# A change to a kernel

A Trainium2 kernel in raw Bass. Each change is traced through the code before it is run; then its result is given, and at the end why.

## The inputs

From the reference program:

~~~python
D_MODEL = 1024
BATCH = 1
SEQ = 512
DEPTH = 2
N_A_LAYERS = DEPTH // 2
N_B_LAYERS = DEPTH - N_A_LAYERS
EPS = 1e-6
A_HEADS = 8
A_DK = 128
A_DV = 256
A_QK_W = A_HEADS * A_DK
A_V_W = A_HEADS * A_DV
A_CONV_CH = 2 * A_QK_W + A_V_W
A_IN_W = A_CONV_CH + A_V_W + 2 * A_HEADS
CONV_W = 4
CHUNK = 64
B_Q_HEADS = 32
B_KV_HEADS = 4
B_GROUP = B_Q_HEADS // B_KV_HEADS
B_HD = 64
B_W = B_Q_HEADS * B_HD
B_KV_W = B_KV_HEADS * B_HD
WINDOW = 128
BLOCK = 128
N_BUCKETS = 32
MAX_DIST = 128
N_MIXERS = 2
POOL_WINDOWS = (2, 4, 8, 16)
N_POOL_GROUPS = len(POOL_WINDOWS)
POOL_GROUP_DIM = D_MODEL // N_POOL_GROUPS
CONV_KERNEL = 31
D_FF = ((8 * D_MODEL // 3 + 255) // 256) * 256
RMS_EPS = 1e-6
LN_EPS = 1e-5
FFN_RESIDUAL_WEIGHT = 0.5
N_POOL_LAYERS = len(range(0, DEPTH, N_MIXERS))
N_CONV_LAYERS = len(range(1, DEPTH, N_MIXERS))
_drawn_inputs = setup_inputs
def setup_inputs(seed=0):
    out = dict(first_inputs(seed))
    for name, value in second_inputs(seed + 1).items():
        if name != "x":
            out[name + "_2"] = value
    return out
def setup_inputs(seed=0):
    import zlib
    import numpy as np
    out = dict(_drawn_inputs(seed))
    spreads = {}
    factors = {'a_norm': 2.756,
     'a_o_gain': 4.891,
     'kv_norm': 8.0,
     'k_gain': 8.0,
     'b_norm': 8.0,
     'b_q_gain': 8.0,
     'b_sinks': 64.0,
     'pool_b_2': 200.0,
     'conv_b_pw1_2': 200.0,
     'conv_b_dw_2': 200.0,
     'conv_ln_b_2': 200.0,
     'conv_b_pw2_2': 200.0,
     'norm_g_2': 8.0,
     'ffn_w_in_2': 4.272,
     'ffn_w_out_2': 4.262,
     'pool_w_2': 2.956,
     'pool_scale_2': 32.184,
     'conv_w_pw1_2': 35.339,
     'conv_w_dw_2': 35.662,
     'conv_ln_g_2': 64.0,
     'conv_w_pw2_2': 26.998}
    for name, (base, spread) in spreads.items():
        noise = np.random.default_rng([zlib.crc32(name.encode()), seed]).standard_normal(out[name].shape)
        drawn = base * np.exp(spread * noise) if base else spread * noise
        out[name] = __import__('jax').numpy.asarray(drawn.astype(out[name].dtype))
    for name, factor in factors.items():
        out[name] = (out[name] * factor).astype(out[name].dtype)
    return out
~~~

## The kernel

This version passes the check below. Parts that the changes do not touch are left out, as marked.

~~~python
import math
from contextlib import ExitStack
import numpy as np
import concourse.bass as bass
from concourse import mybir
F32 = mybir.dt.float32
F32R = mybir.dt.float32r
ACT = mybir.ActivationFunctionType
ALU = mybir.AluOpType
P = 128
D = 1024
T = 512
KC = D // P
TC = T // P
A_HEADS, A_DK, A_DV, TAPS = 8, 128, 256, 4
A_QK_W, A_V_W = A_HEADS * A_DK, A_HEADS * A_DV
A_Z0 = 2 * A_QK_W + A_V_W
A_AB0 = A_Z0 + A_V_W
A_PAIRS = A_HEADS // 2
B_HEADS, B_KV, B_HD = 32, 4, 64
B_W, B_KV_W = B_HEADS * B_HD, B_KV * B_HD
WINDOW = 128
BUCKETS, MAX_DIST = 32, 128
FF = 2816
# ... lines 25 to 31 stand in the diff
TILE = 2048
MASKED = -1e30
EPS, LN_EPS = 1e-6, 1e-5
A_BODY = "IIIIIIOO"
A_TILES = "IIII" + A_BODY * (A_PAIRS - 1) + "IIOO"
B_STEPS = B_HEADS // 4
B_TILES = "II" + "IIO" * (B_STEPS - 1) + "O"
FF_TILES = "II" + "IIO" * (FF_STEPS - 1) + "O"
TILES = A_TILES + "II" + B_TILES
# ... lines 41 to 50 left out
T_PW1 = len(TILES)
TILES += "I" * 8
T_PW2 = len(TILES)
# ... lines 54 to 57 left out
CHUNK_CREDIT, SPLIT_CREDIT, IN_CREDIT, OUT_CREDIT = 1, 2, 4, 8
def chunks_before(t):
    return sum(CHUNKS[k] for k in TILES[:t])
def in_before(t):
    return 2 * TILES[:t].count("I")
# ... lines 63 to 66 left out
def at(f, t, i, period):
    return f(t) if i is None else i * (f(t + period) - f(t)) + f(t)
class Marks:
    def __init__(self, sem, names):
        self.sem, self.names = sem, names
        self.n, self.pos, self.next = len(names), {x: k for k, x in enumerate(names)}, 0
# ... lines 73 to 83 left out
    def before(self, eng, name, i=0):
# ... lines 85 to 93 left out
PARAMS = {}
# ... lines 95 to 100 left out
        PARAMS[name] = row
# ... lines 102 to 105 left out
        PARAMS[name] = row
        row += n
_place()
def build(nc, x, a_norm, a_w_in, a_conv, a_A_log, a_dt_bias, a_o_gain, a_w_out, kv_norm, w_kv,
# ... lines 110 to 113 left out
    with ctx:
        def sb(name, shape, dt=F32, into=ctx):
            return into.enter_context(nc.sbuf_tensor(name, shape, dt))
        def sem(name):
            return ctx.enter_context(nc.semaphore(name))
# ... lines 119 to 126 left out
        cols = sb("cols", [P, 5 * P])
        ident = sb("ident", [P, P])
        ones = sb("ones", [P, P])
# ... lines 130 to 134 left out
        block_mask = sb("block_mask", [P, LEVELS + 1, BK])
        eps = sb("eps", [P, 4])
# ... lines 137 to 147 left out
        with ExitStack() as s:
            n_sq = sb("n_sq", [P, 2, T], into=s)
            n_sum = sb("n_sum", [P, T], into=s)
            n_rb = sb("n_rb", [P, T], into=s)
            n_rstd = sb("n_rstd", [P, T], into=s)
            n_h = sb("n_h", [P, 2, T], into=s)
        with ExitStack() as s:
            sb("below_setup", [P, NORM_COLS], into=s)
            param_rows = sb("param_rows", [P, 5, P], into=s)
            x_tok = sb("x_tok", [P, TC, D], into=s)
# ... lines 158 to 179 left out
        binv_T, binv = b_wide[:, 0, 0:8 * BK], b_wide[:, 0, 8 * BK:16 * BK]
        bprod = b_wide[:, 1, 0:8 * BK]
        hinv, hprod = masked[:, 0, 0:16 * BK], masked[:, 1, 0:16 * BK]
# ... lines 183 to 205 left out
            f_hid = sb("f_hid", [P, 2, T], into=s)
            pool_g = sb("pool_g", [P, 4, TC, 256], into=s)
            pool_bs = sb("pool_bs", [P, KC], into=s)
            sb("above_b", [P, B_COLS - 4 * T - 4 * TC * 256 - KC], into=s)
            band = sb("band", [P, 4, TC, P + 2 * POOL_PAD], into=s)
        with ExitStack() as s:
            sb("below_d", [P, NORM_COLS], into=s)
# ... lines 213 to 224 stand in the diff
        rel_scratch = nc.dram_tensor("rel_scratch", [B_HEADS, 3 * P], F32, kind="Internal").ap()
        rel_band = bass.AP(tensor=rel_scratch.tensor, offset=0, ap=[[3 * P, B_HEADS], [1, P], [1, 2 * P]])
        gate_scratch = nc.dram_tensor("gate_scratch", [2, A_HEADS, T], F32, kind="Internal").ap()
        gate_rows = [bass.AP(tensor=gate_scratch.tensor, offset=u * A_HEADS * T, ap=[[T, A_HEADS], [0, P], [1, T]])
                     for u in range(2)]
        ps = ctx.enter_context(nc.psum_tensor("ps", [P, 8, T], F32))
        raw_loaded = [sem("raw_loaded0"), sem("raw_loaded1")]
# ... lines 232 to 234 left out
        in_free = sem("in_free")
# ... lines 236 to 239 left out
        sq_ready, sum_ready, stat_ready = sem("sq_ready"), sem("sum_ready"), sem("stat_ready")
        root_ready, inv_ready, wide_ready, bcast_ready, rstd_ready = (
            sem("root_ready"), sem("inv_ready"), sem("wide_ready"), sem("bcast_ready"), sem("rstd_ready"))
        hf_ready, h_hi_ready, h_ready = sem("hf_ready"), sem("h_hi_ready"), sem("h_ready")
        x_loaded, rows_clear, rows_loaded, small_loaded = (
            sem("x_loaded"), sem("rows_clear"), sem("rows_loaded"), sem("small_loaded"))
        cols_ready, x_ready = sem("cols_ready"), sem("x_ready")
        setup_pe, rel_ready, rel_stored = sem("setup_pe"), sem("rel_ready"), sem("rel_stored")
        rel_chain = sem("rel_chain")
        gate_stored, gate_loaded = sem("gate_stored"), sem("gate_loaded")
        SMALL = 16 * 5
# ... lines 251 to 259 stand in the diff
        out_stored, y_ready, y_pe = sem("out_stored"), sem("y_ready"), sem("y_pe")
        def col(name, k):
            c = PARAMS[name] + k
            return cols[:, c:c + 1]
        def cols256(w, c):
            return w[:, c].rearrange("(k p) n -> p k n", p=P)
        def rows256(w, r):
            return w[r, :].rearrange("(k p) n -> p k n", p=P)
        def load(sp, t, src, i=None, period=0):
            sp.wait_ge(lo_done, at(lambda u: u - 2 + SPLIT_CREDIT + 1, t, i, period))
            n = 1024 if len(src.shape) == 3 and src.shape[1] == 2 else 256
            dst = w_raw[:, t % 2].rearrange("p (k n) -> p k n", n=n)
            sp.dma_start(dst, src).then_inc(raw_loaded[t % 2], 16)
        def round_tile(act, t, i=None, period=0):
            act.wait_ge(raw_loaded[t % 2], at(lambda u: 16 * (u // 2 + 1), t, i, period))
            if t >= 2 or i is not None:
                act.wait_ge(chunk_done, at(lambda u: chunks_before(u - 1) + CHUNK_CREDIT, t, i, period))
            nc.scalar.activation(w_hi[:, t % 2], w_raw[:, t % 2], ACT.Copy).then_inc(hi_done, 1)
        def split_tile(dve, t, i=None, period=0):
            dve.wait_ge(hi_done, at(lambda u: u + 1, t, i, period))
            nc.vector.tensor_tensor(w_lo[:, t % 2], w_raw[:, t % 2], w_hi[:, t % 2].bitcast(F32),
                                    ALU.subtract).then_inc(lo_done, 1)
        def arriving(pe, h_from, wh, wl, banks):
            for k in range(KC):
                pe.wait_ge(h_ready, h_from + k + 1)
                for c in range(2):
                    w, dst = slice(k * 256 + c * P, k * 256 + c * P + P), ps[:, banks[c]]
                    nc.tensor.matmul(dst, wh[:, w], h_hi[:, k], start=k == 0, stop=False)
                    nc.tensor.matmul(dst, wh[:, w], h_lo[:, k], start=False, stop=False)
                    ins = nc.tensor.matmul(dst, wl[:, w], h_hi[:, k], start=False, stop=k == KC - 1)
                    if k == KC - 1:
                        ins.then_inc(chunk_done, 1)
        def products(dst, terms):
            for k, (wh, wl, xh, xl) in enumerate(terms):
                last = k == len(terms) - 1
                nc.tensor.matmul(dst, wh, xh, start=(k == 0), stop=False)
                nc.tensor.matmul(dst, wh, xl, start=False, stop=False)
                m = nc.tensor.matmul(dst, wl, xh, start=False, stop=last)
            return m
        def pe_tile(pe, t, i=None, period=0, h_from=None, all_free=False, between=None):
            kind, slot = TILES[t], t % 2
            pe.wait_ge(lo_done, at(lambda u: u + 1 + SPLIT_CREDIT, t, i, period))
            wh, wl = w_hi[:, slot], w_lo[:, slot]
            if kind == "I":
                bank = 2 * ((in_before(t) // 2) % 2)
                pe.wait_ge(in_free, at(in_before, t, i, period) + (IN_CREDIT if all_free else IN_CREDIT - 2))
                if h_from is not None:
                    arriving(pe, h_from, wh, wl, (bank, bank + 1))
                    return
                for c in range(2):
                    terms = []
                    for k in range(KC):
                        w = slice(k * 256 + c * P, k * 256 + c * P + P)
                        terms.append((wh[:, w], wl[:, w], h_hi[:, k], h_lo[:, k]))
                    products(ps[:, bank + c], terms).then_inc(chunk_done, 1)
                    if c == 0 and between is not None:
                        between()
            else:
                pe.wait_ge(pair_ready, at(lambda u: pairs_before(u) + 1, t, i, period))
                buf = pairs_before(t) % 2
                for n in range(8):
                    pe.wait_ge(out_free, at(out_before, t, i, period) + (n - 4 + OUT_CREDIT + 1))
                    terms = []
                    for k in range(2):
                        w = slice(k * D + n * P, k * D + n * P + P)
                        terms.append((wh[:, w], wl[:, w], a_hi[:, buf, k], a_lo[:, buf, k]))
                    products(ps[:, 4 + n % 4], terms).then_inc(chunk_done, 1)
        def add_chunks(dve, t, ns, i=None, period=0, scale=1.0, bias=None, stat=None):
            for n in ns:
                dve.wait_ge(chunk_done, at(chunks_before, t, i, period) + (n + 1 + CHUNK_CREDIT))
                src = ps[:, 4 + n % 4]
                if bias is not None:
                    ins = nc.vector.scalar_tensor_tensor(xT[:, n], src, col(bias, n), xT[:, n], ALU.add, ALU.add)
                else:
                    ins = nc.vector.scalar_tensor_tensor(xT[:, n], src, scale, xT[:, n], ALU.mult, ALU.add)
                ins.then_inc(out_free, 1)
                if stat is not None and n >= 2:
                    dve_sum(dve, stat, n - 1)
        def wait_chunk(eng, t, c, i=None, period=0):
            eng.wait_ge(chunk_done, at(chunks_before, t, i, period) + (c + 1 + CHUNK_CREDIT))
        def out_added(eng, t, n):
            eng.wait_ge(out_free, out_before(t) + n + 1 + OUT_CREDIT)
        def in_all_free(eng, t, i=None, period=0):
            eng.wait_ge(in_free, at(in_before, t, i, period) + IN_CREDIT)
        def out_all_free(eng, t, i=None, period=0):
            eng.wait_ge(out_free, at(out_before, t, i, period) + OUT_CREDIT)
        def act_squares(act, m, ready, src=None):
            for n in range(KC):
                ready(act, n)
                if n >= 2:
                    act.wait_ge(sum_ready, 7 * m + n - 1)
                elif m and n == 1:
                    act.wait_ge(stat_ready, m)
                elif m:
                    act.wait_ge(sum_ready, 7 * m)
                nc.scalar.activation(n_sq[:, n % 2], (xT if src is None else src)[:, n], ACT.Square).then_inc(sq_ready, 1)
        def pe_sums(pe, m, t, bank=6):
            out_all_free(pe, t)
            pe.wait_ge(total_ready, m + 1 if m < LN_STAT else m)
            for c in range(TC):
                ins = nc.tensor.matmul(ps[:, bank, c:c + 1], n_sum[:, c * P:c * P + P], ones[:, 0:1], start=True, stop=True)
            ins.then_inc(stat_ready, 1)
        def pe_stat(pe, m, t):
            pe_sums(pe, m, t)
            pe_spread(pe, m)
        def pe_spread(pe, m):
            pe.wait_ge(wide_ready, SPREAD.index(m) + 1)
            for c in range(TC):
                ins = nc.tensor.matmul(ps[:, 7, c * P:c * P + P], n_rb[:, c * P:c * P + P], ident[:],
                                       start=True, stop=True)
            ins.then_inc(bcast_ready, 1)
        def act_root(act, m, e=0, bank=6):
# ... lines 372 to 378 stand in the diff
            dve.wait_ge(sq_ready, 8 * m + n + 1)
            if n > 1:
                dve.wait_ge(sum_ready, 7 * m + n)
# ... lines 382 to 388 stand in the diff
        def dve_widen(dve, m):
            dve_inverse(dve, m)
            dve.wait_ge(inv_ready, m + 1)
            nc.vector.tensor_copy(n_rb[:].rearrange("p (c q) -> p c q", q=P),
                                  tok[:, 4:8].rearrange("p (c o) -> p c o", o=1).to_broadcast([P, TC, P])
                                  ).then_inc(wide_ready, 1)
        def dve_copied(dve, m):
            dve.wait_ge(bcast_ready, SPREAD.index(m) + 1)
# ... lines 397 to 406 stand in the diff
            if meanwhile is not None:
                meanwhile(dve)
            if copied:
                dve_copied(dve, m)
            else:
                dve.wait_ge(bcast_ready, SPREAD.index(m) + 1)
        def dve_h(dve, m, q, gain, prev_tile=None):
            rstd = n_rstd[:] if m in COPIED else ps[:, 7]
            if prev_tile is not None:
                wait_chunk(dve, prev_tile, 1)
            for n in range(KC + 1):
# ... lines 418 to 422 left out
                if n >= 1:
                    dve.wait_ge(h_hi_ready, 8 * q + n)
                    nc.vector.tensor_tensor(h_lo[:, n - 1], n_h[:, (n - 1) % 2],
                                            h_hi[:, n - 1].bitcast(F32), ALU.subtract).then_inc(h_ready, 1)
        def act_h(act, q, after={}):
            for n in range(KC):
                act.wait_ge(hf_ready, 8 * SCALED.index(q) + n + 1)
                nc.scalar.activation(h_hi[:, n], n_h[:, n % 2], ACT.Copy).then_inc(h_hi_ready, 1)
                if n in after:
                    after[n]()
        def act_gained(act, m, q, t, gain, last=None):
            for n in range(KC):
                out_added(act, t, n)
                nc.scalar.activation(h_hi[:, n], xT[:, n], ACT.Copy, scale=col(*gain(n))).then_inc(h_hi_ready, 1)
                if n == KC - 1 and last is not None:
                    round_tile(act, last)
                if n >= 2:
                    act.wait_ge(sum_ready, 7 * m + n - 1)
                else:
                    act.wait_ge(stat_ready, m)
                nc.scalar.activation(n_sq[:, n % 2], xT[:, n], ACT.Square).then_inc(sq_ready, 1)
        def dve_gained(dve, q, gain, add):
            for n in range(KC + 1):
                if n < KC:
                    add(n)
                if n >= 1:
                    dve.wait_ge(h_hi_ready, 8 * q + n)
                    nc.vector.scalar_tensor_tensor(h_lo[:, n - 1], xT[:, n - 1], col(*gain(n - 1)),
                                                   h_hi[:, n - 1].bitcast(F32), ALU.mult, ALU.subtract
                                                   ).then_inc(h_ready, 1)
        def gp_sums(pool, m):
            pool.wait_ge(stat_ready, m)
            for n in range(1, KC):
                pool.wait_ge(sq_ready, 8 * m + n + 1)
                if n > 1:
                    pool.wait_ge(sum_ready, 7 * m + n)
                ins = nc.gpsimd.tensor_tensor(n_sum[:], n_sq[:, 0] if n == 1 else n_sum[:], n_sq[:, n % 2], ALU.add)
                if n < KC - 1:
                    ins.then_inc(sum_ready, 2 if n == 1 else 1)
                else:
                    ins.then_inc(total_ready, 1)
        NA = len(A_BODY)
        heads = (0, 1)
        lv = range(1, LEVELS)
        ROWS = [slice(BK * n, BK * n + BK) for n in range(4)]
# ... lines 468 to 592 left out
            gates_dve.done("be", v.tensor_tensor(g["beta_exp"][:], g["beta_exp"][:], g["beta"][:], ALU.mult))
# ... lines 594 to 597 left out
        def pe_filler(pe, tiles, i=None, period=0, h_from=None):
            def parts():
                for u in tiles:
                    pe.wait_ge(lo_done, at(lambda w: w + 1 + SPLIT_CREDIT, u, i, period))
                    wh, wl = w_hi[:, u % 2], w_lo[:, u % 2]
                    if h_from is not None and u == tiles[0]:
                        pe.wait_ge(in_free, in_before(u) + IN_CREDIT)
# ... lines 605 to 608 left out
                    for c in range(2):
                        pe.wait_ge(in_free, at(in_before, u, i, period) + (c - 1 + IN_CREDIT))
                        for k in range(KC):
                            w, dst = slice(k * 256 + c * P, k * 256 + c * P + P), ps[:, c]
# ... lines 613 to 760 left out
        def act_take_q(act, c, i):
# ... lines 762 to 770 left out
            nc.scalar.activation(conv_in[:, c % 2, TAPS - 1:], ps[:, c % 2], ACT.Copy).then_inc(in_free, 1)
# ... lines 772 to 796 left out
        def act_a(act, i):
            fn = nc.scalar.activation
            last = last_pair(i)
            def take_z(c):
                t, r, period = a_tile_at(c // 2, i)
                wait_chunk(act, t, c % 2, r, period)
                fn(z_gate[:, c], ps[:, c % 2], ACT.Copy).then_inc(in_free, 1)
# ... lines 804 to 815 left out
            for c in (2, 3, 0, 1):
                a_pe.wait(act, f"ss{c}", i)
                e, scale = (1, 1.0 / A_DK) if c < 2 else (2, 1.0 / 64)
# ... lines 819 to 825 left out
            for a in heads:
                a_gp.wait(act, f"msk{a}", i)
                for c in range(TC):
                    ins = fn(decay[:, a, c * P:c * P + P], masked[:, a, c * P:c * P + P], ACT.Exp,
                             bias=gate["neg_cum"][:, c, bass.ds(i * 2 + a, 1)])
# ... lines 831 to 880 left out
            for a in heads:
                for d in range(2):
                    a_dve.wait(act, f"gt{a}{d}", i)
                    fn(a_hi[:, a, d], z_gate[:, 2 * a + d], ACT.Copy).then_inc(a_hi_ready, 1)
# ... lines 885 to 895 left out
        def dve_pair(dve, t, src, i=None, period=0):
            buf = pairs_before(t) % 2
            for d in range(2):
                dve.wait_ge(a_hi_ready, at(lambda u: 2 * pairs_before(u), t, i, period) + (d + 1))
                ins = nc.vector.tensor_tensor(a_lo[:, buf, d], src[:, d], a_hi[:, buf, d].bitcast(F32), ALU.subtract)
            ins.then_inc(pair_ready, 1)
        def dve_tap(dve, c, j, i, n=None):
            v = nc.vector
            if j == 0:
# ... lines 905 to 908 left out
                dve.wait_ge(in_free, at(in_before, t, r, period) + (2 + IN_CREDIT))
            w = (0, 8)[c == 2] if c < 4 else 16 + c - 4
            step = 2 if c < 4 else 4
            for u in range(2):
                src = conv_in[:, u, j:j + T]
                row = PARAMS["a_conv"] + j * 32 + w + u
                tap = cols[:, row:row + 1] if n is not None else cols[:, bass.ds(i * step + (row + step), 1)]
                dst = qkv[:, c + u]
# ... lines 917 to 939 left out
        def dve_a(dve, i):
# ... lines 941 to 954 left out
            for c in (2, 3, 0, 1):
                a_act.wait(dve, f"rs{c}", i)
                dst = qn[:, c] if c < 2 else qkv[:, c]
# ... lines 958 to 1129 left out
        def act_kv(act):
            fn = nc.scalar.activation
            round_tile(act, T_KV + 1)
            for c in range(4):
                wait_chunk(act, T_KV + c // 2, c % 2)
                fn(kvf[:, c], ps[:, c], ACT.Copy).then_inc(in_free, 1)
                if c < 2:
                    act.wait_ge(in_free, in_before(T_KV) + c + 1 + IN_CREDIT)
# ... lines 1138 to 1201 left out
        def pe_b(pe, j, pp):
# ... lines 1203 to 1206 left out
            def scores(b):
# ... lines 1208 to 1213 left out
                else:
                    b_dve.wait(pe, f"add{b - 1}{pp}", j)
# ... lines 1216 to 1272 left out
        def act_q_take(act, c, t, i, j, pp):
            wait_chunk(act, t, c, i, NB)
            q_act.done(f"sq{c}{pp}", nc.scalar.activation(q_sq[:, c], ps[:, c], ACT.Square))
            nc.scalar.activation(q_cur[:, 1 - pp, c], ps[:, c], ACT.Copy).then_inc(in_free, 1)
        def act_z_take(act, c, t, i, pp):
            wait_chunk(act, t, c, i, NB)
            nc.scalar.activation(zb_gate[:, 1 - pp, c], ps[:, c], ACT.Silu).then_inc(in_free, 1)
# ... lines 1280 to 1286 left out
        def act_b(act, j, pp):
# ... lines 1288 to 1324 left out
            for c in range(2):
                b_dve.wait(act, f"gt{c}{pp}", j)
                fn(a_hi[:, pp, c], zb_gate[:, pp, c], ACT.Copy).then_inc(a_hi_ready, 1)
# ... lines 1328 to 1416 left out
        def ff_silu(act, t, c, i=None):
            act.wait_ge(in_free, at(in_before, t, i, 6) + (c + 1 + IN_CREDIT))
            nc.scalar.activation(f_gate[:, c], f_gate[:, c], ACT.Silu).then_inc(f_silu, 1)
        def gp_gated(pool, f, s, i=None):
            for c in range(2):
                pool.wait_ge(f_silu, f_count(f, s, c, i))
                nc.gpsimd.tensor_tensor(f_gate[:, c], f_gate[:, c], n_rstd[:], ALU.mult).then_inc(f_gated, 1)
# ... lines 1424 to 1428 left out
        def ff_round(act, f, t, i=None):
            for c in range(2):
                act.wait_ge(in_free, at(in_before, t, i, 6) + (c + 3 + IN_CREDIT))
                buf = a_buf(f, t)
                nc.scalar.activation(a_hi[:, buf, c], f_hid[:, c], ACT.Copy).then_inc(a_hi_ready, 1)
# ... lines 1434 to 1457 left out
        def ff_scale(dve, t, c, i=None):
            wait_chunk(dve, t, c, i, 6)
            nc.vector.tensor_tensor(f_gate[:, c], ps[:, c], n_rstd[:], ALU.mult).then_inc(in_free, 1)
        def ff_product(dve, f, t, s, i=None):
            n = pairs_before(a_tile(f, t))
            dve.wait_ge(pair_ready, n if i is None else i * 2 + n)
            for c in range(2):
                wait_chunk(dve, t + 1, c, i, 6)
                dve.wait_ge(f_gated, f_count(f, s, c, i))
                nc.vector.tensor_tensor(f_hid[:, c], f_gate[:, c], ps[:, 2 + c], ALU.mult).then_inc(in_free, 1)
        def ff_pair(dve, f, t, i=None):
            u = a_tile(f, t)
            base, buf = pairs_before(u), pairs_before(u) % 2
            for d in range(2):
                n = 2 * base + d + 1
                dve.wait_ge(a_hi_ready, n if i is None else i * 4 + n)
# ... lines 1474 to 1512 left out
        def gp_pool_consts(pool):
# ... lines 1514 to 1521 left out
            for g in range(4):
# ... lines 1523 to 1535 left out
                step(pool.affine_select(out=band[:, g], in_=band[:, g], compare_op=ALU.is_ge, fill=0.0,
                                        base=half - POOL_PAD - 1, pattern=[[0, TC], [1, width_]],
# ... lines 1538 to 1544 left out
        def pe_pool(pe, q):
            mm = nc.tensor.matmul
            wh, wl = w_hi[:, T_POOL % 2], w_lo[:, T_POOL % 2]
            def by_matrix(g):
# ... lines 1549 to 1551 left out
                for c in range(TC):
# ... lines 1553 to 1557 left out
                    ins = products(ps[:, POOL_BANK[g] + c // 2, (c % 2) * 256:(c % 2) * 256 + 256], terms)
                ins.then_inc(pool_g_made, 1)
            def pooled(g):
                pe.wait_ge(pool_g_out, (1, 3, 3, 4)[g])
                for n in (2 * g, 2 * g + 1):
                    pe.wait_ge(out_free, out_before(T_POOL) + (n - 4 + OUT_CREDIT + 1))
                    dst = ps[:, 4 + n % 4]
                    src = lambda c: pool_g[:, g, c, (n % 2) * P:(n % 2) * P + P]
                    for c in range(TC):
                        mm(dst[:, c * P:c * P + P], src(c), band[:, g, c, POOL_PAD:POOL_PAD + P],
                           start=c == 0, stop=False)
                    for c in range(TC):
                        if c:
                            ins = mm(dst[:, c * P - POOL_PAD:c * P], src(c), band[:, g, c, 0:POOL_PAD],
                               start=False, stop=c == TC - 1)
                        if c < TC - 1:
                            mm(dst[:, c * P + P:c * P + P + POOL_PAD], src(c), band[:, g, c, POOL_PAD + P:],
# ... lines 1575 to 1582 left out
            pe_sums(pe, POOL_STAT, T_POOL, bank=4)
# ... lines 1584 to 1589 left out
        def act_pool_out(act, g):
            act.wait_ge(pool_g_made, g + 1)
            act.wait_ge(inv_ready, POOL_STAT + 1)
            for c in range(TC):
                b = POOL_BANK[g] + c // 2
                ins = nc.scalar.activation(pool_g[:, g, c], ps[:, b, (c % 2) * 256:(c % 2) * 256 + 256],
                                           ACT.Copy, scale=tok[:, 4 + c:5 + c])
            ins.then_inc(pool_g_out, 1)
        def act_pool(act, q):
            act_root(act, POOL_STAT, bank=4)
            for g in range(4):
                act_pool_out(act, g)
                for n in (2 * g, 2 * g + 1):
                    act.wait_ge(pool_step, 1)
                    act.wait_ge(h_ready, 8 * q + n + 1)
                    nc.scalar.activation(xT[:, n], xT[:, n], ACT.Identity, bias=pool_bs[:, n:n + 1]).then_inc(pool_biased, 1)
        def dve_pool(dve, q, gain):
            v = nc.vector
            b, c = PARAMS["pool_b"], PARAMS["pool_scale"]
            v.tensor_tensor(pool_bs[:], cols[:, b:b + KC], cols[:, c:c + KC], ALU.mult).then_inc(pool_step, 1)
            dve_inverse(dve, POOL_STAT)
            split_tile(dve, T_POOL + 1)
            def add(n):
                wait_chunk(dve, T_POOL, n)
                dve.wait_ge(pool_biased, n + 1)
                v.scalar_tensor_tensor(xT[:, n], ps[:, 4 + n % 4], col("pool_scale", n), xT[:, n], ALU.mult,
                                       ALU.add).then_inc(out_free, 1)
            dve_gained(dve, q, gain, add)
        NC = 2
        glu_act = sem("glu_act")
# ... lines 1620 to 1671 stand in the diff
            round_tile(act, t + 2, i, NC)
            for c in range(2):
                wait_chunk(act, t + 1, c, i, NC)
                act.wait_ge(in_free, at(in_before, t, i, NC) + (2 * c - 2 + IN_CREDIT))
# ... lines 1676 to 1696 stand in the diff
                                                          scale=col("ln_g", n)))
            def rounded(n):
                ln_act.wait(act, f"s{n}")
                buf = pairs_before(T_PW2 + n // 2) % 2
                nc.scalar.activation(a_hi[:, buf, n % 2], dw_y[:, n], ACT.Copy).then_inc(a_hi_ready, 1)
            for n in (0, 1):
                silu(n)
                rounded(n)
            round_tile(act, T_PW2 + 1)
# ... lines 1706 to 1710 left out
            for s in (2, 3):
                wait_chunk(act, T_PW2 + s - 2, 7)
                rounded(2 * s)
                rounded(2 * s + 1)
                round_tile(act, T_PW2 + s)
            round_tile(act, T_PW2 + 4)
        def dve_glu(dve, base, i=None):
            v, t = nc.vector, T_PW1 + base
            for c in range(2):
                n = base + c
                wait_chunk(dve, t, c, i, NC)
                dve.wait_ge(glu_act, n + 1 if i is None else i * 2 + (n + 1))
                g = glu[:, n:n + 1] if i is None else glu[:, bass.ds(i * 2 + n, 1)]
                bias = col("pw1_b", n) if i is None else cols[:, bass.ds(i * 2 + (PARAMS["pw1_b"] + n), 1)]
                src = ps[:, c:c + 1, :]
                v.scalar_tensor_tensor(g[:, :, DW_PAD:DW_PAD + T], src, bias, glu_s[:, c:c + 1], ALU.add,
# ... lines 1727 to 1735 stand in the diff
                return cols[:, r + KC - 2:r + KC - 1] if i is None else cols[:, bass.ds(i * 2 + r, 1)]
            before = KC // 2 - 1
            for j in range(PE_TAPS, DW):
                if t is not None and j == (PE_TAPS + DW) // 2:
                    split_tile(dve, t + 1, i, NC)
                for c in range(2):
                    n = KC - 2 + c
                    y = dw_y[:, n:n + 1] if i is None else dw_y[:, bass.ds(i * 2 + c, 1)]
                    src = (glu[:, n:n + 1] if i is None else glu[:, bass.ds(i * 2 + c, 1)])[:, :, j:j + T]
                    tap = pc(PARAMS["dw"] + j * KC + c)
                    if j == PE_TAPS:
                        ins = v.tensor_scalar(y, src, tap, pc(PARAMS["dw_b"] + c), ALU.mult, ALU.add)
                    else:
                        done = 2 * (j - PE_TAPS) + c - 1
                        dve.wait_ge(dw_step, before * DW_STEPS + done if i is None else i * DW_STEPS + done)
                        ins = v.scalar_tensor_tensor(y, src, tap, y, ALU.mult, ALU.add)
                    ins.then_inc(dw_step, 1)
        def dve_taps_add(dve, i=None):
            for c in range(2):
                y = dw_y[:, KC - 2 + c:KC - 1 + c] if i is None else dw_y[:, bass.ds(i * 2 + c, 1)]
                done = DW_STEPS - 1 + c
                before = KC // 2 - 1
                dve.wait_ge(dw_step, before * DW_STEPS + done if i is None else i * DW_STEPS + done)
                dve.wait_ge(taps_done, KC + c + 1 if i is None else i * 2 + (c + 3))
# ... lines 1760 to 1768 stand in the diff
            split_tile(dve, T_PW1 + 1)
            split_tile(dve, T_PW1 + 2)
# ... lines 1771 to 1784 stand in the diff
                scaled(n)
            dve_pair(dve, T_PW2, dw_y[:, 0:2])
            split_tile(dve, T_PW2 + 1)
            scaled(4)
            scaled(5)
            dve_pair(dve, T_PW2 + 1, dw_y[:, 2:4])
            scaled(6)
            scaled(7)
            for s in range(3):
                add_chunks(dve, T_PW2 + s, range(0 if s == 0 else 2, 8))
                if s < 2:
                    add_chunks(dve, T_PW2 + s + 1, range(0, 2))
                    dve_pair(dve, T_PW2 + s + 2, dw_y[:, 2 * s + 4:2 * s + 6])
                    split_tile(dve, T_PW2 + s + 2)
            split_tile(dve, T_FF[3])
            dve_gained(dve, 8, gain_of("norm_g", 5 * KC), lambda n: add_chunks(dve, T_PW2 + 3, (n,), bias="pw2_b"))
# ... lines 1801 to 1805 left out
        def over_partitions(v, n):
            return bass.AP(tensor=v.tensor, offset=v.offset, ap=[[0, P], [1, n]])
        def act_loads(act):
            ld = lambda dst, src: act.dma_start(dst, src).then_inc(small_loaded, 16)
# ... lines 1810 to 1816 left out
        def load_rows(eng, half):
            n = 0
            for name, v, rows in (
# ... lines 1820 to 1833 left out
                r, b = PARAMS[name] % P, PARAMS[name] // P
# ... lines 1835 to 1840 left out
            dw = dw_w[0].rearrange("k (c p) -> (k c) p", p=P)
            eng.dma_start(param_rows[:, 1], dw[0:P]).then_inc(rows_loaded, 16)
            eng.dma_start(param_rows[0:DW_ROWS - P, 2], dw[P:DW_ROWS]).then_inc(rows_loaded, 16)
            for name, v in (("k_gain", k_gain.rearrange("(o d) -> o d", o=1)), ("q_gain", b_q_gain)):
                r = PARAMS[name] % P
# ... lines 1846 to 1938 left out
        def act_setup(act):
            act.sem_inc(in_free, IN_CREDIT)
        wab_round, wab_ready = sem("wab_round"), sem("wab_ready")
        def dve_setup(dve):
# ... lines 1943 to 1951 left out
            v.tensor_copy(cols[:], ps[:, 0:2].rearrange("p k t -> p (k t)")[:, 0:5 * P]).then_inc(cols_ready, 1)
        def dve_first_tile(dve):
            dve.wait_ge(wab_round, 1)
            nc.vector.tensor_tensor(wab_lo[:], wab_raw[:], wab_hi[:].bitcast(F32), ALU.subtract).then_inc(wab_ready, 1)
# ... lines 1956 to 1978 left out
        def act_output(act):
            for q in range(0, TC, 2):
                act.wait_ge(y_pe, q + 1)
                nc.scalar.activation(y_tok[:, q], ps[:, 2 * q:2 * q + 2].rearrange("p k t -> p (k t)"),
                                     ACT.Copy).then_inc(y_act, 1)
# ... lines 1984 to 2064 left out
        def _(pool):
# ... lines 2066 to 2073 left out
            def bias_load(j, pp):
                b_dve.before(pool, f"add3{pp}", j)
                pool.dma_start(bias_cur[:, pp], rel_band[bass.ds(j * 8 + 4 * pp, 4)].rearrange("h q s -> q h s")
# ... lines 2077 to 2085 left out
            gp_sums(pool, POOL_STAT)
# ... lines 2087 to 2094 left out
        def _(act):
# ... lines 2096 to 2099 left out
            nc.scalar.activation(wab_hi[:], wab_raw[:], ACT.Copy).then_inc(wab_round, 1)
            round_tile(act, 0)
            act_root(act, 0)
# ... lines 2103 to 2111 left out
            act_root(act, 1)
# ... lines 2113 to 2118 left out
            for pp in range(2):
                act_b(act, B_KV - 1, pp)
            act_gained(act, 2, 3, T_B_END - 1, gain_of("norm_g", 0), last=T_FF[0] + 1)
            act_ff(act, 0, 2)
            act_gained(act, POOL_STAT, 4, end_of(0), gain_of("norm_g", KC), last=T_POOL + 1)
            act_pool(act, 4)
            act_gained(act, 4, 5, T_POOL, gain_of("norm_g", 2 * KC), last=T_FF[1] + 1)
# ... lines 2126 to 2131 stand in the diff
            ln_act.begin(act)
            act_conv(act, 7)
            act_gained(act, 8, 8, T_PW2 + 3, gain_of("norm_g", 5 * KC), last=T_FF[3] + 1)
            act_ff(act, 3, 8)
            act_squares(act, 9, added(end_of(3)))
            act_root(act, 9)
            act_output(act)
        @block.vector
        def _(dve):
            dve_setup(dve)
            dve_rstd(dve, 0, meanwhile=dve_first_tile)
# ... lines 2143 to 2155 left out
            dve_rstd(dve, 1, copied=True)
# ... lines 2157 to 2168 left out
            dve_rstd(dve, 6)
            dve_h(dve, 6, 7, gain_of("norm_g", 4 * KC))
            ln_dve.begin(dve)
            dve.sem_inc(taps_added, 2)
            dve_conv(dve, 7)
            dve_ff(dve, 3, 8, dve_ff_stat(dve, 9))
            dve_rstd(dve, 9, copied=True)
            dve_output(dve, 9)
        @block.tensor
        def _(pe):
# ... lines 2179 to 2203 left out
            pe.sem_inc(taps_done, 2)
# ... lines 2205 to 2227 left out
~~~

## The check

Each version is built for the chip and then run in the instruction-level simulator with its race detector on. The run must end, and the outputs must be finite and agree with the reference within bounds. A version can fail by a data race, a semaphore race, a deadlock, NaN or inf, wrong values, a read of memory that it has not written, or a refusal by the build. The simulator fills memory that was never written with NaN and refuses most reads of bytes that still belong to an earlier tile. The race detector takes semaphore waits and drains, with what follows from them, as order. Queue order serves between TensorE's matmuls and transposes, except in the row-tile case below; on another engine it does not order a compute instruction's write after an earlier compute instruction's read, whatever the distance. It also counts as data races, when nothing orders them, two engines on one PSUM bank and 32-partition quadrant, reads included; two matmuls from different row tiles of one tiling mode into one bank and quadrant; and two Pool instructions in which different Q7 cores both read or both write the same 16 partitions, the cores being counted from each operand's start partition. A wait on an engine's compute instruction covers its earlier compute instructions. Most reads of SBUF or PSUM bytes last written under another tensor's name are refused, padding included.

## Change 1, to the kernel above

~~~diff
--- before.py
+++ after.py
@@ -25,7 +25,9 @@
 FF_STEPS = FF // 256
 DW = 31
 DW_PAD = DW // 2
-PE_TAPS = 11
+SHIFTS = 4
+PE_STEPS = 5
+PE_TAPS = SHIFTS * PE_STEPS
 POOL_PAD = 8
 LEVELS = 5
 BK = 32
@@ -213,12 +215,9 @@
             glu = sb("glu", [P, KC, T + 2 * DW_PAD], into=s)
             glu_s = sb("glu_s", [P, 2, T], into=s)
             dw_y = sb("dw_y", [P, KC, T], into=s)
-            glu_hi = sb("glu_hi", [P, 2, T + 2 * DW_PAD], F32R, into=s)
-            glu_lo = sb("glu_lo", [P, 2, T + 2 * DW_PAD], F32R, into=s)
-            taps_hi = sb("taps_hi", [P, PE_TAPS, KC], F32R, into=s)
-            taps_lo = sb("taps_lo", [P, PE_TAPS, KC], F32R, into=s)
-            diag_hi = sb("diag_hi", [P, 2, PE_TAPS, P], F32R, into=s)
-            diag_lo = sb("diag_lo", [P, 2, PE_TAPS, P], F32R, into=s)
+            shifted = sb("shifted", [P, 2, 4, T + PE_TAPS - SHIFTS], into=s)
+            taps_x = sb("taps_x", [P, 4, PE_STEPS, KC], into=s)
+            tap_blocks = sb("tap_blocks", [P, 2, 4 * PE_STEPS, BK], into=s)
         with ExitStack() as s:
             sb("below_out", [P, NORM_COLS], into=s)
             y_tok = sb("y_tok", [P, TC, D], into=s)
@@ -251,9 +250,10 @@
         FIRST_TILE = {1: T_KV, 6: T_PW1}
         LN_STAT = 7
         POOL_STAT = 3
-        COPIED = (1, 2, 4, 5, 7, 8, 9)
+        COPIED = (1, 2, 4, 5, 8, 9)
+        ROOTED = [m for m in range(10) if m != LN_STAT]
         SCALED = (0, 1, 2, 7)
-        SPREAD = [m for m in range(10) if m != POOL_STAT]
+        SPREAD = [m for m in range(10) if m not in (POOL_STAT, LN_STAT)]
         junk_ready = sem("junk_ready")
         total_ready = sem("total_ready")
         bias_loaded = [sem("bias_loaded0"), sem("bias_loaded1")]
@@ -372,7 +372,7 @@
             nc.scalar.activation(table_junk[:], eps[:, 0:1], ACT.Sqrt).then_inc(junk_ready, 1)
             act.wait_ge(stat_ready, m + 1)
             if m:
-                act.wait_ge(inv_ready, m)
+                act.wait_ge(inv_ready, ROOTED.index(m))
             nc.scalar.activation(tok[:, 0:4], ps[:, bank, 0:4], ACT.Sqrt, bias=eps[:, e:e + 1],
                                  scale=1.0 / D).then_inc(root_ready, 1)
         def dve_sum(dve, m, n):
@@ -382,7 +382,7 @@
             nc.vector.tensor_tensor(n_sum[:], n_sq[:, 0] if n == 1 else n_sum[:], n_sq[:, n % 2],
                                     ALU.add).then_inc(sum_ready, 2 if n == 1 else 1)
         def dve_inverse(dve, m):
-            dve.wait_ge(root_ready, m + 1)
+            dve.wait_ge(root_ready, ROOTED.index(m) + 1)
             if m:
                 dve.wait_ge(wide_ready, len([k for k in SPREAD if k < m]))
             nc.vector.reciprocal(tok[:, 4:8], tok[:, 0:4]).then_inc(inv_ready, 1)
@@ -397,10 +397,9 @@
             nc.vector.tensor_copy(n_rstd[:], ps[:, 7]).then_inc(rstd_ready, 1)
             dve.wait_ge(rstd_ready, COPIED.index(m) + 1)
         def dve_rstd(dve, m, copied=False, meanwhile=None):
-            if m != LN_STAT:
-                dve.wait_ge(sq_ready, 8 * m + 8)
-                dve.wait_ge(sum_ready, 7 * m + 7)
-                nc.vector.tensor_tensor(n_sum[:], n_sum[:], n_sq[:, (KC - 1) % 2], ALU.add).then_inc(total_ready, 1)
+            dve.wait_ge(sq_ready, 8 * m + 8)
+            dve.wait_ge(sum_ready, 7 * m + 7)
+            nc.vector.tensor_tensor(n_sum[:], n_sum[:], n_sq[:, (KC - 1) % 2], ALU.add).then_inc(total_ready, 1)
             if m in FIRST_TILE:
                 split_tile(dve, FIRST_TILE[m])
             dve_widen(dve, m)
@@ -1620,52 +1619,69 @@
         glu_pad = sem("glu_pad")
         dw_step = sem("dw_step")
         taps_done, diag_ready = sem("taps_done"), sem("diag_ready")
-        glu_hi_done, glu_lo_done, taps_split = sem("glu_hi_done"), sem("glu_lo_done"), sem("taps_split")
         taps_added = sem("taps_added")
+        taps_moved, glu_moved, ln_logs, ln_rstd = sem("taps_moved"), sem("glu_moved"), sem("ln_logs"), sem("ln_rstd")
         DW_STEPS = 2 * (DW - PE_TAPS)
-        tap_rows = cols[:, PARAMS["dw"]:PARAMS["dw"] + PE_TAPS * KC]
+        GLU_MOVES = 16 * 4 * SHIFTS
         ln_pe = Marks(sem("ln_pe"), ["sum"])
         ln_dve = Marks(sem("ln_dve"), [f"c{n}" for n in range(KC)] + [f"n{n}" for n in range(KC)])
         ln_act = Marks(sem("ln_act"), [f"s{n}" for n in range(KC)])
         def pe_taps(pe, i=None):
-            pe.wait_ge(glu_lo_done, KC // 2 if i is None else i + 1)
             pe.wait_ge(taps_added, KC if i is None else i * 2 + 2)
             for c in range(2):
-                pe.wait_ge(diag_ready, 4 * (KC // 2) - 2 + 2 * c if i is None else i * 4 + (2 + 2 * c))
-                products(ps[:, 4 + c], [(diag_hi[:, c, j], diag_lo[:, c, j], glu_hi[:, c, j:j + T],
-                                         glu_lo[:, c, j:j + T]) for j in range(PE_TAPS)]).then_inc(taps_done, 1)
+                pe.wait_ge(diag_ready, KC - 1 + c if i is None else i * 2 + (1 + c))
+                pe.wait_ge(glu_moved, (KC - 1 + c) * GLU_MOVES if i is None else i * (2 * GLU_MOVES) + (1 + c) * GLU_MOVES)
+                for j in range(PE_STEPS):
+                    for g, r in enumerate(ROWS):
+                        ins = nc.tensor.matmul(ps[r, 4 + c], tap_blocks[:, c, g * PE_STEPS + j],
+                                               shifted[:, c, g, j * SHIFTS:j * SHIFTS + T], start=j == 0, stop=j == PE_STEPS - 1)
+                ins.then_inc(taps_done, 1)
         def pe_conv(pe, m, q):
             for k in range(NC):
                 pe_tile(pe, T_PW1 + k, h_from=8 * q if k == 0 else None)
             with pe.Fori(0, KC // 2 - 1) as i:
-                for k in range(NC):
-                    pe_tile(pe, T_PW1 + NC + k, i, NC, all_free=k == 0)
+                t = T_PW1 + NC
+                pe_tile(pe, t, i, NC, between=lambda: pe.wait_ge(in_free, at(in_before, t, i, NC) + IN_CREDIT))
                 pe_taps(pe, i)
-            pe_taps(pe)
+                pe_tile(pe, t + 1, i, NC)
             in_all_free(pe, T_PW2)
             for n in range(KC):
-                if n in (0, KC - 2):
-                    pe.wait_ge(taps_added, KC if n == 0 else KC + 2)
+                if n == 0:
+                    pe.wait_ge(taps_added, KC)
+                elif n == KC - 2:
+                    pe_taps(pe)
+                    pe.wait_ge(taps_added, KC + 2)
                 ins = nc.tensor.matmul(ps[:, 0], ones[:], dw_y[:, n], start=n == 0, stop=n == KC - 1)
             ln_pe.done("sum", ins)
             for n in range(KC):
                 pe.wait_ge(sq_ready, 8 * m + n + 1)
-                for c in range(TC):
-                    ins = nc.tensor.matmul(ps[:, 6, c:c + 1], n_sq[:, n % 2, c * P:c * P + P], ones[:, 0:1],
-                                           start=n == 0 and c == 0, stop=n == KC - 1 and c == TC - 1)
-                ins.then_inc(sum_ready if n < KC - 1 else stat_ready, 1)
-            pe_spread(pe, m)
+                nc.tensor.matmul(ps[:, 6], ones[:], n_sq[:, n % 2], start=n == 0, stop=n == KC - 1
+                                 ).then_inc(sum_ready if n < KC - 1 else stat_ready, 1)
             for s in range(4):
                 pe_tile(pe, T_PW2 + s)
         def gp_taps(pool):
-            pool.wait_ge(taps_split, 2)
+            pool.wait_ge(taps_moved, 16 * 4 * SHIFTS)
             with pool.Fori(0, KC // 2) as i:
                 for c in range(2):
                     pool.wait_ge(taps_done, i * 2 + (1 + c))
-                    for dst, src in ((diag_hi, taps_hi), (diag_lo, taps_lo)):
-                        tap = src[:, :, bass.ds(i * 2 + c, 1)].bitcast(F32).to_broadcast([P, PE_TAPS, P])
-                        nc.gpsimd.tensor_tensor(dst[:, c], ident[:].rearrange("p (o q) -> p o q", o=1)
-                                                .to_broadcast([P, PE_TAPS, P]), tap, ALU.mult).then_inc(diag_ready, 1)
+                    tap = (taps_x[:, :, :, bass.ds(i * 2 + c, 1)].rearrange("p g j o -> p (g j) o")
+                           .to_broadcast([P, 4 * PE_STEPS, BK]))
+                    nc.gpsimd.tensor_tensor(tap_blocks[:, c], block_mask[:, LEVELS:LEVELS + 1].to_broadcast([P, 4 * PE_STEPS, BK]),
+                                            tap, ALU.mult).then_inc(diag_ready, 1)
+        def act_taps(act):
+            tap_rows = cols[:, PARAMS["dw"]:PARAMS["dw"] + PE_TAPS * KC].rearrange("p (j u n) -> p u j n", u=SHIFTS, n=KC)
+            for u, to in enumerate(ROWS):
+                for g, r in enumerate(ROWS):
+                    act.dma_start(taps_x[to, g], tap_rows[r, u]).then_inc(taps_moved, 16)
+        def act_shifted(act, base, c, i=None):
+            n = base + c
+            act.wait_ge(in_free, at(in_before, T_PW1 + base, i, NC) + (2 * c + 2 + IN_CREDIT))
+            act.wait_ge(taps_done, n + 1 if i is None else i * 2 + (n + 1))
+            for u, to in enumerate(ROWS):
+                for g, r in enumerate(ROWS):
+                    src = glu[r, n:n + 1] if i is None else glu[r, bass.ds(i * 2 + n, 1)]
+                    act.dma_start(shifted[to, c, g], src[:, :, u:u + T + PE_TAPS - SHIFTS].rearrange("p o t -> p (o t)")
+                                  ).then_inc(glu_moved, 16)
         def act_glu(act, base, i=None):
             t = T_PW1 + base
             round_tile(act, t + 1, i, NC)
@@ -1676,21 +1692,16 @@
                 bias = (col("pw1_b", KC + base + c) if i is None
                         else cols[:, bass.ds(i * 2 + (PARAMS["pw1_b"] + KC + base + c), 1)])
                 nc.scalar.activation(glu_s[:, c], ps[:, 2 + c], ACT.Sigmoid, bias=bias).then_inc(glu_act, 1)
-        def act_glu_hi(act, i=None):
-            act.wait_ge(in_free, in_before(T_PW2) + IN_CREDIT if i is None
-                        else at(in_before, T_PW1 + NC, i, NC) + IN_CREDIT)
-            act.wait_ge(taps_done, KC if i is None else i * 2 + 2)
-            g = glu[:, KC - 2:KC] if i is None else glu[:, bass.ds(i * 2, 2)]
-            nc.scalar.activation(glu_hi[:], g, ACT.Copy).then_inc(glu_hi_done, 1)
+                act_shifted(act, base, c, i)
         def act_conv(act, m):
-            nc.scalar.activation(taps_hi[:].rearrange("p j n -> p (j n)"), tap_rows, ACT.Copy).then_inc(glu_hi_done, 1)
             act_glu(act, 0)
             with act.Fori(0, KC // 2 - 1) as i:
-                act_glu_hi(act, i)
                 act_glu(act, NC, i)
-            act_glu_hi(act)
             act_squares(act, m, lambda e, n: ln_dve.wait(e, f"c{n}"), dw_y)
-            act_root(act, m, 3)
+            act.wait_ge(stat_ready, m + 1)
+            nc.scalar.activation(n_rb[:], ps[:, 6], ACT.Ln, bias=eps[:, 3:4], scale=1.0 / D).then_inc(ln_logs, 1)
+            act.wait_ge(ln_logs, 1)
+            nc.scalar.activation(n_rstd[:], n_rb[:], ACT.Exp, scale=-0.5).then_inc(ln_rstd, 1)
             def silu(n):
                 ln_dve.wait(act, f"n{n}")
                 ln_act.done(f"s{n}", nc.scalar.activation(dw_y[:, n], dw_y[:, n], ACT.Silu, bias=col("ln_b", n),
@@ -1727,9 +1738,6 @@
                                        ALU.mult).then_inc(in_free, 2)
         def dve_taps(dve, i=None, t=None):
             v = nc.vector
-            dve.wait_ge(glu_hi_done, KC // 2 + 1 if i is None else i + 2)
-            g = glu[:, KC - 2:KC] if i is None else glu[:, bass.ds(i * 2, 2)]
-            v.tensor_tensor(glu_lo[:], g, glu_hi[:].bitcast(F32), ALU.subtract).then_inc(glu_lo_done, 1)
             if t is not None:
                 split_tile(dve, t, i, NC)
             def pc(r):
@@ -1760,9 +1768,6 @@
                 nc.vector.tensor_tensor(y, y, ps[:, 4 + c:5 + c, :], ALU.add).then_inc(taps_added, 1)
         def dve_conv(dve, m):
             v = nc.vector
-            dve.wait_ge(glu_hi_done, 1)
-            v.tensor_tensor(taps_lo[:].rearrange("p j n -> p (j n)"), tap_rows, taps_hi[:].rearrange("p j n -> p (j n)").bitcast(F32),
-                            ALU.subtract).then_inc(taps_split, 2)
             v.memset(glu[:, :, 0:DW_PAD], 0.0).then_inc(glu_pad, 1)
             v.memset(glu[:, :, DW_PAD + T:], 0.0).then_inc(glu_pad, 1)
             dve.wait_ge(glu_pad, 2)
@@ -1771,14 +1776,14 @@
             dve_glu(dve, 0)
             with dve.Fori(0, KC // 2 - 1) as i:
                 dve_taps(dve, i, T_PW1 + NC + 1)
+                dve_taps_add(dve, i)
                 dve_glu(dve, NC, i)
-                dve_taps_add(dve, i)
             dve_taps(dve)
             dve_taps_add(dve)
             ln_pe.wait(dve, "sum")
             for n in range(KC):
                 ln_dve.done(f"c{n}", v.scalar_tensor_tensor(dw_y[:, n], ps[:, 0], -1.0 / D, dw_y[:, n], ALU.mult, ALU.add))
-            dve_rstd(dve, m, copied=True)
+            dve.wait_ge(ln_rstd, 1)
             def scaled(n):
                 ln_dve.done(f"n{n}", v.tensor_tensor(dw_y[:, n], dw_y[:, n], n_rstd[:], ALU.mult))
             for n in range(4):
@@ -2126,6 +2131,7 @@
             act_ff(act, 1, 4)
             act_gained(act, 5, 6, end_of(1), gain_of("norm_g", 3 * KC), last=T_FF[2] + 1)
             act_ff(act, 2, 5)
+            act_taps(act)
             act_squares(act, 6, added(end_of(2)))
             act_root(act, 6)
             act_h(act, 7)
~~~

### Trace

1. The hunks in diff order.
 - Constants: PE_TAPS goes from 11 to 20 (SHIFTS 4 × PE_STEPS 5).
 - SBUF: glu_hi/lo, taps_hi/lo and diag_hi/lo go; shifted, taps_x and tap_blocks come.
 - COPIED loses 7, ROOTED is new, SPREAD loses 7.
 - act_root's inv_ready wait and dve_inverse's root_ready wait use ROOTED.index.
 - dve_rstd loses its LN_STAT branch.
 - Semaphores glu_hi_done, glu_lo_done and taps_split go; taps_moved, glu_moved, ln_logs and ln_rstd come.
 - pe_taps is 32-column matmuls into ps[r, 4+c].
 - pe_conv is reordered, and its variance goes to bank 6 over all 512 columns.
 - gp_taps builds tap_blocks.
 - act_taps and act_shifted are new DMAs from ACT.
 - act_conv computes rstd by Ln and Exp.
 - dve_taps and dve_conv lose their splits; dve_taps_add moves before dve_glu.
 - act_taps is called after `act_ff(act, 2, 5)`.

2. Space: the removed tensors, per partition in words, are 2·1084 + 2·88 + 2·2816 = 7976. The new ones are 2·4·528 = 4224, 4·5·8 = 160 and 2·20·32 = 1280, in all 5664. It shrinks.

3. Indices: does `src[:, :, u:u + T + PE_TAPS - SHIFTS]` run over? u = 3 ends at 3 + 528 = 531, and glu has 542 columns. In pe_taps, j = 4 reads 16 to 528, the width of shifted. Row 32u+p of shifted holds channel 32g+p moved by u, and taps_x row 32u+p holds tap 4j+u of channel 32g+p, so the contraction sums four taps. The result lands at rows 32g, matching dw_y. Taps 0–19 are covered; dve_taps takes 20–30. Layer LEVELS of block_mask must be the 32-wide identity; its fill is left out.

4. PSUM legality: four matmul chains with K = 128 use one row tile and four column quadrants of bank 4+c. Each has start at j = 0. The Trainium skill's PSUM page gives the cleared region as bank × written quadrants, so one group's start leaves the other groups' bits alone. Both operands are F32.

5. tap_blocks and shifted reuse: taps_done starts at 2. gp_taps waits i*2+1+c: 1, 2, 3, 4, up to 8. Waiting 3 means the first c = 0 product finished, so the overwrite is safe. act_shifted for n = 2 waits i*2+3, also that product. pe_taps waits diag_ready 1, 2 at i = 0, 5, 6 at i = 2 and 7, 8 in the tail; Pool makes 8. These close.

6. glu_moved: each n adds 16 DMAs × 16 = 256. PE waits 256, 512, and in the tail 1792, 2048. Totals agree. Can c = 1's DMAs contribute to the 256 meant for c = 0? act_shifted for n = 1 waits only in_free and taps_done ≥ 2, which holds at the start, so both batches can be in flight on one semaphore. The DMA page says completion is not FIFO per issuing engine and asks for one semaphore per in-flight slot. This suspicion stays open as a possible semaphore race; it depends on how DMA increments from the same queue are treated.

7. Loop progress, i = 0: PE runs tile T_PW1+2 (already split), with `between` waiting until all inputs are free. It then runs pe_taps with taps_added ≥ 2 (preset) and tile T_PW1+3. DVE splits +3, runs its taps, splits +4 (ACT rounds it after tile +2), adds after taps_done 3 and 4, then runs dve_glu. ACT waits for tile +3's chunks, which come after pe_taps. Nothing waits in a circle. In the tail, taps_added reaches 2 + 6 = 8 for the first sums and the second pe_taps, then 10 for n = 6 and 7. dve_taps_add waits 9 and 10, and taps_done ends at 10.

8. Variance: all-ones stationary gives every row of bank 6 the column sums, so Ln(scale·s + eps) and Exp(-0.5·) give rstd on [128, 512]. n_rb's old reader, PE's spread for m = 6, completed before DVE scaled h for tile T_PW1; ACT's Ln comes after stat_ready 8. n_rstd's earlier users belong to the prior FF layer. ln_logs orders Ln before Exp. The arithmetic closes.

9. Statistic counters once m = 7 makes no root. root_ready: m = 0..6 gives 7, and m = 8 gives the eighth; dve_inverse waits ROOTED.index(8)+1 = 8. In act_root(8) the inv_ready wait is ROOTED.index(8) = 7, which agrees. wide_ready before m = 8 is len of SPREAD below 8: {0,1,2,4,5,6} = 6, which agrees. bcast_ready uses SPREAD.index, and rstd_ready uses COPIED.index. total_ready: pe_sums waits m for m ≥ 8, and 7 has none, so 8 at m = 8.

10. inv_ready also has a waiter in dve_widen, which the diff leaves alone: `dve_inverse(dve, m)` then `dve.wait_ge(inv_ready, m + 1)`. The printed increment is in dve_inverse, `nc.vector.reciprocal(...).then_inc(inv_ready, 1)`. Before the change, dve_conv's `dve_rstd(dve, m, copied=True)` for m = 7 supplied the eighth; now it is `dve.wait_ge(ln_rstd, 1)`. Counts: m = 0..6, with POOL_STAT's own dve_inverse at 3, give 7. The next reciprocal, m = 8, makes 8, while dve_widen waits for 9. The m = 8 call sits in dve_ff's unprinted lines, but the printed `dve_rstd(dve, 9, copied=True)` shows it too: 9 increments at most against a wait of 10. The wait stands on DVE itself, which would have to issue the missing reciprocal, so nothing releases it.

11. act_taps overwrites section-D space after the third FF's ACT work; the offset, over 13,000 words past the base, is far above f_hid and pool_g. Pool-layer readers of band finished behind out_free waits ACT took in act_gained. This does not outrank step 10.

12. Ranking: step 6's shared semaphore lies earlier in time but rests on how same-queue DMA completions are judged. Step 10 holds on every schedule: DVE stops at inv_ready after the last FF's statistic, ACT and PE wait behind it, and the output never leaves. The forecast is a hang, with a semaphore race as the runner-up.

Verdict before the run: it deadlocks (chance of passing: 4 in 100).

### Result

The version failed with a semaphore race.

~~~text
SemaphoreRace: PE (I-12402) waits for semaphore $172 glu_moved >= 256, which can be met by Activation (I-2780) (incremented it to 16), Activation (I-2781) (incremented it to 32), Activation (I-2782) (incremented it to 48), Activation (I-2783) (incremented it to 64), Activation (I-2784) (incremented it to 80), Activation (I-2785) (incremented it to 96), Activation (I-2786) (incremented it to 112), Activation (I-2787) (incremented it to 128), Activation (I-2788) (incremented it to 144), Activation (I-2789) (incremented it to 160), Activation (I-2790) (incremented it to 176), Activation (I-2791) (incremented it to 192), Activation (I-2792) (incremented it to 208), Activation (I-2793) (incremented it to 224), Activation (I-2794) (incremented it to 240), Activation (I-2795) (incremented it to 256) and also by Activation (I-2786) (incremented it to 112), Activation (I-2787) (incremented it to 
~~~

## Trying a fix

Step 6 found it: I-2780 to I-2795 are c = 0's sixteen DMAs making 256 for PE I-12402; the cut alternative set, starting at I-2786, presumably draws on c = 1's. Each c needs its own semaphore. Step 10's `inv_ready` and the tail's lost DVE wait need mending too.

~~~diff
--- before.py
+++ after.py
@@ -389,5 +389,5 @@
         def dve_widen(dve, m):
             dve_inverse(dve, m)
-            dve.wait_ge(inv_ready, m + 1)
+            dve.wait_ge(inv_ready, ROOTED.index(m) + 1)
             nc.vector.tensor_copy(n_rb[:].rearrange("p (c q) -> p c q", q=P),
                                   tok[:, 4:8].rearrange("p (c o) -> p c o", o=1).to_broadcast([P, TC, P])
@@ -1621,5 +1621,6 @@
         taps_done, diag_ready = sem("taps_done"), sem("diag_ready")
         taps_added = sem("taps_added")
-        taps_moved, glu_moved, ln_logs, ln_rstd = sem("taps_moved"), sem("glu_moved"), sem("ln_logs"), sem("ln_rstd")
+        taps_moved, ln_logs, ln_rstd = sem("taps_moved"), sem("ln_logs"), sem("ln_rstd")
+        glu_moved = [sem("glu_moved0"), sem("glu_moved1")]
         DW_STEPS = 2 * (DW - PE_TAPS)
         GLU_MOVES = 16 * 4 * SHIFTS
@@ -1631,5 +1632,5 @@
             for c in range(2):
                 pe.wait_ge(diag_ready, KC - 1 + c if i is None else i * 2 + (1 + c))
-                pe.wait_ge(glu_moved, (KC - 1 + c) * GLU_MOVES if i is None else i * (2 * GLU_MOVES) + (1 + c) * GLU_MOVES)
+                pe.wait_ge(glu_moved[c], KC // 2 * GLU_MOVES if i is None else i * GLU_MOVES + GLU_MOVES)
                 for j in range(PE_STEPS):
                     for g, r in enumerate(ROWS):
@@ -1682,5 +1683,5 @@
                     src = glu[r, n:n + 1] if i is None else glu[r, bass.ds(i * 2 + n, 1)]
                     act.dma_start(shifted[to, c, g], src[:, :, u:u + T + PE_TAPS - SHIFTS].rearrange("p o t -> p (o t)")
-                                  ).then_inc(glu_moved, 16)
+                                  ).then_inc(glu_moved[c], 16)
         def act_glu(act, base, i=None):
             t = T_PW1 + base
@@ -1738,4 +1739,5 @@
                                        ALU.mult).then_inc(in_free, 2)
         def dve_taps(dve, i=None, t=None):
+            in_all_free(dve, T_PW2 if i is None else T_PW1 + NC, i, NC)
             v = nc.vector
             if t is not None:
~~~

Each `glu_moved[c]` reaches 256 per round and 1024 in the tail; the next round's DMAs wait on `taps_done` from a product after PE's wait. `dve_widen` now waits 8 and 9 for m = 8 and 9. `in_all_free` orders the tail's `glu` reads after `dve_glu`, which the deleted `glu_hi_done` wait had done. One more semaphore is used. Races over reused section-D bytes, or counters in left-out lines, remain the main risk; a pass is likelier than not. Chance of passing: 77 in 100.

The patched version passed the check.

The run confirms that no race or hang remains under the check; the patched version was not run on a chip. Two semaphores cure the race and keep both batches in flight. The `ROOTED.index(m) + 1` wait and `in_all_free` were not tested alone. In the loop `in_all_free` looks redundant, since `split_tile` waits for a rounding that ACT issues after its `in_free` waits; in the tail it supplies the order.

## Why change 1 failed

Among DMA increments on one semaphore, one that a wait did not count is safe only when it is ordered after that wait or after the counted increments; the `c` = 1 DMAs were neither. Before the change, single ACT and DVE instructions filled `glu_hi` and `glu_lo`, one increment each per trip. A chip could be harmed: the Trainium skill's DMA page reports stale data on trn2 when two in-flight DMAs shared a semaphore.

The trace in hindsight. Step 6 had the fault, then left it open as depending "on how DMA increments from the same queue are treated". The DMA page it cited bears on that: completion is not FIFO per issuing engine, and it advises one semaphore per in-flight slot. Step 12 then ranked the later hang first. Yet the `glu_moved` wait is met in the first trip of the conv loop, well before the FF statistic where `inv_ready` stalls, so the race comes first in the run.

Step 10's count is sound: 8 increments against a wait for 9 at m = 8, whose call stands in left-out lines, and 9 against 10 at the printed call for m = 9. No run reached that hang; the patched version removes it with `ROOTED.index(m) + 1`.

One place was not visited: the removed `dve.wait_ge(glu_hi_done, ...)` in `dve_taps`. In the tail call there is no `split_tile`, and the `c` = 1 tap at `j == PE_TAPS` reads `glu` just written by `dve_glu` with no wait between. Only the `c` = 0 tap lies between the write and that read. The check takes semaphore waits and drains as order, so this is likely a further data race, which no run showed; the added `in_all_free` covers it. On the chip it may do no harm, since the Vector page reports that one intervening Vector instruction removed the stale read.

To carry over. When a change issues batches of DMAs that a consumer awaits by count, check that each later batch on the same semaphore is ordered after the earlier wait or after the increments which that wait counts. If it is ordered after neither, the count does not say which batch landed.
